# Loading the first expert key tiles and splitting two of them during the mixer phase, in the mixer's weight ring, with semaphores shared by both phases

A Trainium2 kernel in raw Bass, reviewed for correctness before it was run.

## The reference

~~~python
import math
import jax, jax.numpy as jnp
from jax import lax
import numpy as np
D_MODEL = 1024
BATCH = 1
SEQ = 512
DEPTH = 1
CHUNK = 64
QBLOCK = 128
PEER_BLOCK = 128
D_MIX = D_MODEL
SSD_WIDTH = D_MIX // 2
SSD_HEAD_DIM = 64
SSD_HEADS = SSD_WIDTH // SSD_HEAD_DIM
SSD_GROUPS = 2
SSD_HPG = SSD_HEADS // SSD_GROUPS
SSD_STATE = 128
SSD_CONV = 4
SSD_CONV_CH = SSD_WIDTH + 2 * SSD_GROUPS * SSD_STATE
DIFF_WIDTH = D_MIX - SSD_WIDTH
DIFF_HEAD_DIM = 64
DIFF_HEADS = DIFF_WIDTH // (2 * DIFF_HEAD_DIM)
ROPE_THETA = 10000.0
IN_WIDTH = SSD_WIDTH + SSD_CONV_CH + SSD_HEADS + 3 * DIFF_WIDTH
PEER_HEADS = 8
PEER_NKEYS = 128
PEER_EXPERTS = PEER_NKEYS * PEER_NKEYS
PEER_TOPK = 16
PEER_QDIM = 256
PEER_HALF = PEER_QDIM // 2
PLE_DIM = 256
EPS = 1e-6
kernel_name = "hybrid_ssd_diffattn_peer_block"
def rms_norm(x, g):
    xf = x.astype(jnp.float32)
    y = xf * lax.rsqrt(jnp.mean(xf * xf, axis=-1, keepdims=True) + EPS)
    return (y * g.astype(jnp.float32)).astype(x.dtype)
def causal_depthwise_conv(u, w, b):
    out = lax.conv_general_dilated(
        u, w[:, None, :].astype(u.dtype), window_strides=(1,),
        padding=[(w.shape[0] - 1, 0)],
        dimension_numbers=("NWC", "WIO", "NWC"),
        feature_group_count=u.shape[-1])
    return out + b.astype(u.dtype)
def ssd_mixer(z, xbc, dt_raw, conv_w, conv_b, dt_bias, a_log, d_skip, norm_g):
    b, L, _ = z.shape
    nc = L // CHUNK
    xbc = jax.nn.silu(causal_depthwise_conv(xbc, conv_w, conv_b))
    xs, bm, cm = jnp.split(xbc, [SSD_WIDTH, SSD_WIDTH + SSD_GROUPS * SSD_STATE], axis=-1)
    xs = xs.reshape(b, nc, CHUNK, SSD_GROUPS, SSD_HPG, SSD_HEAD_DIM)
    bm = bm.reshape(b, nc, CHUNK, SSD_GROUPS, SSD_STATE)
    cm = cm.reshape(b, nc, CHUNK, SSD_GROUPS, SSD_STATE)
    dt = jax.nn.softplus(dt_raw.astype(jnp.float32) + dt_bias.astype(jnp.float32))
    dt = dt.reshape(b, nc, CHUNK, SSD_GROUPS, SSD_HPG)
    a = -jnp.exp(a_log.astype(jnp.float32)).reshape(SSD_GROUPS, SSD_HPG)
    a_cs = jnp.cumsum(dt * a, axis=2)
    xdt = xs * dt[..., None]
    tri = jnp.tril(jnp.ones((CHUNK, CHUNK), dtype=bool))[:, :, None, None]
    seg = a_cs[:, :, :, None] - a_cs[:, :, None, :]
    lmat = jnp.exp(jnp.where(tri, seg, -jnp.inf))
    cb = jnp.einsum("bclgn,bcsgn->bclsg", cm, bm)
    y_diag = jnp.einsum("bclsg,bclsgr,bcsgrp->bclgrp", cb, lmat, xdt)
    decay_states = jnp.exp(a_cs[:, :, -1:] - a_cs)
    states = jnp.einsum("bclgn,bclgr,bclgrp->bcgrpn", bm, decay_states, xdt)
    chunk_decay = jnp.exp(a_cs[:, :, -1])
    def step(carry, inp):
        st, dec = inp
        return carry * dec[..., None, None] + st, carry
    init = jnp.zeros((b, SSD_GROUPS, SSD_HPG, SSD_HEAD_DIM, SSD_STATE), states.dtype)
    _, prev = lax.scan(step, init, (jnp.moveaxis(states, 1, 0), jnp.moveaxis(chunk_decay, 1, 0)))
    prev = jnp.moveaxis(prev, 0, 1)
    y_off = jnp.einsum("bclgn,bcgrpn,bclgr->bclgrp", cm, prev, jnp.exp(a_cs))
    y = y_diag + y_off + d_skip.reshape(SSD_GROUPS, SSD_HPG, 1) * xs
    y = y.reshape(b, L, SSD_WIDTH).astype(z.dtype)
    yg = (y * jax.nn.silu(z)).reshape(b, L, SSD_GROUPS, SSD_WIDTH // SSD_GROUPS)
    yg = rms_norm(yg, norm_g.reshape(SSD_GROUPS, -1))
    return yg.reshape(b, L, SSD_WIDTH)
def rope(x, cos, sin):
    half = x.shape[-1] // 2
    c = cos[:, :, None, None, :]
    s = sin[:, :, None, None, :]
    xf = x.astype(jnp.float32)
    x1, x2 = xf[..., :half], xf[..., half:]
    return jnp.concatenate([x1 * c - x2 * s, x2 * c + x1 * s], axis=-1).astype(x.dtype)
def diff_attention(q, k, v, positions, q_norm_g, k_norm_g, lam_vecs, out_norm_g, lam_init):
    b, L, _ = q.shape
    q = q.reshape(b, L, DIFF_HEADS, 2, DIFF_HEAD_DIM)
    k = k.reshape(b, L, DIFF_HEADS, 2, DIFF_HEAD_DIM)
    v = v.reshape(b, L, DIFF_HEADS, 2 * DIFF_HEAD_DIM)
    inv_freq = 1.0 / (ROPE_THETA ** (jnp.arange(0, DIFF_HEAD_DIM, 2, dtype=jnp.float32) / DIFF_HEAD_DIM))
    ang = positions[..., None].astype(jnp.float32) * inv_freq
    cos, sin = jnp.cos(ang), jnp.sin(ang)
    q = rope(rms_norm(q, q_norm_g), cos, sin)
    k = rope(rms_norm(k, k_norm_g), cos, sin)
    lv = lam_vecs.astype(jnp.float32)
    lam = jnp.exp(jnp.sum(lv[0] * lv[1])) - jnp.exp(jnp.sum(lv[2] * lv[3])) + lam_init
    scale = DIFF_HEAD_DIM ** -0.5
    outs = []
    for blk in range(L // QBLOCK):
        q0 = blk * QBLOCK
        kend = q0 + QBLOCK
        s = jnp.einsum("bqhcd,bkhcd->bhcqk", q[:, q0:kend], k[:, :kend]).astype(jnp.float32) * scale
        q_chunk = (q0 + jnp.arange(QBLOCK)) // CHUNK
        k_chunk = jnp.arange(kend) // CHUNK
        mask = k_chunk[None, :] <= q_chunk[:, None]
        probs = jax.nn.softmax(jnp.where(mask, s, -jnp.inf), axis=-1)
        attn = probs[:, :, 0] - lam * probs[:, :, 1]
        outs.append(jnp.einsum("bhqk,bkhe->bqhe", attn.astype(v.dtype), v[:, :kend]))
    o = jnp.concatenate(outs, axis=1)
    o = rms_norm(o, out_norm_g) * (1.0 - lam_init)
    return o.reshape(b, L, DIFF_WIDTH)
def peer_ffn(xn, wq, sub_k1, sub_k2, expert_u, expert_v):
    b, L, d = xn.shape
    xb = xn.reshape((b * L) // PEER_BLOCK, PEER_BLOCK, d)
    def block(xt):
        q = (xt @ wq).reshape(PEER_BLOCK, PEER_HEADS, 2, PEER_HALF)
        s1 = jnp.einsum("thd,kd->thk", q[:, :, 0], sub_k1).astype(jnp.float32)
        s2 = jnp.einsum("thd,kd->thk", q[:, :, 1], sub_k2).astype(jnp.float32)
        v1, i1 = lax.top_k(s1, PEER_TOPK)
        v2, i2 = lax.top_k(s2, PEER_TOPK)
        cand = (v1[..., :, None] + v2[..., None, :]).reshape(PEER_BLOCK, PEER_HEADS, PEER_TOPK * PEER_TOPK)
        cidx = (i1[..., :, None] * PEER_NKEYS + i2[..., None, :]).reshape(PEER_BLOCK, PEER_HEADS, PEER_TOPK * PEER_TOPK)
        top, pos = lax.top_k(cand, PEER_TOPK)
        eidx = jnp.take_along_axis(cidx, pos, axis=-1)
        g = jax.nn.softmax(top, axis=-1)
        u = expert_u[eidx]
        act = jax.nn.gelu(jnp.einsum("td,thkd->thk", xt, u), approximate=False)
        w = (act.astype(jnp.float32) * g).astype(xt.dtype)
        return jnp.einsum("thk,thkd->td", w, expert_v[eidx])
    return lax.map(block, xb).reshape(b, L, d)
def setup_inputs(seed: int = 0) -> dict:
    key = jax.random.key(seed)
    ks = jax.random.split(key, 32)
    def nrm(k, shape, scale):
        return jax.random.normal(k, shape, jnp.float32) * scale
    def gain(k, shape):
        return 1.0 + 0.05 * jax.random.normal(k, shape, jnp.float32)
    x = jax.random.normal(ks[0], (BATCH, SEQ, D_MODEL), jnp.float32)
    p = jax.random.normal(ks[1], (DEPTH, BATCH, SEQ, PLE_DIM), jnp.float32)
    offsets = jax.random.randint(ks[2], (BATCH, 1), 0, 64, dtype=jnp.int32) * CHUNK
    positions = (offsets + jnp.arange(SEQ, dtype=jnp.int32)[None, :]).astype(jnp.int32)
    dt = jnp.exp(jax.random.uniform(ks[3], (DEPTH, SSD_HEADS), jnp.float32)
                 * (math.log(0.1) - math.log(0.001)) + math.log(0.001))
    dt_bias = dt + jnp.log(-jnp.expm1(-dt))
    a_log = jnp.log(jax.random.uniform(ks[4], (DEPTH, SSD_HEADS), jnp.float32, 1.0, 16.0))
    return {
        "x": x,
        "p": p,
        "positions": positions,
        "norm_mix_g": gain(ks[5], (DEPTH, D_MODEL)),
        "w_in": nrm(ks[6], (DEPTH, D_MODEL, IN_WIDTH), D_MODEL ** -0.5),
        "conv_w": nrm(ks[7], (DEPTH, SSD_CONV, SSD_CONV_CH), SSD_CONV ** -0.5),
        "conv_b": nrm(ks[8], (DEPTH, SSD_CONV_CH), 0.02),
        "dt_bias": dt_bias,
        "a_log": a_log,
        "d_skip": gain(ks[9], (DEPTH, SSD_HEADS)),
        "ssd_norm_g": gain(ks[10], (DEPTH, SSD_WIDTH)),
        "q_norm_g": gain(ks[11], (DEPTH, DIFF_HEAD_DIM)),
        "k_norm_g": gain(ks[12], (DEPTH, DIFF_HEAD_DIM)),
        "lam_vecs": nrm(ks[13], (DEPTH, 4, DIFF_HEAD_DIM), 0.1),
        "diff_norm_g": gain(ks[14], (DEPTH, 2 * DIFF_HEAD_DIM)),
        "w_out": nrm(ks[15], (DEPTH, D_MIX, D_MODEL), D_MIX ** -0.5),
        "norm_ffn_g": gain(ks[16], (DEPTH, D_MODEL)),
        "peer_wq": nrm(ks[17], (DEPTH, D_MODEL, PEER_HEADS * PEER_QDIM), D_MODEL ** -0.5),
        "peer_k1": nrm(ks[18], (DEPTH, PEER_NKEYS, PEER_HALF), PEER_HALF ** -0.5),
        "peer_k2": nrm(ks[19], (DEPTH, PEER_NKEYS, PEER_HALF), PEER_HALF ** -0.5),
        "peer_u": nrm(ks[20], (DEPTH, PEER_EXPERTS, D_MODEL), D_MODEL ** -0.5),
        "peer_v": nrm(ks[21], (DEPTH, PEER_EXPERTS, D_MODEL), (PEER_HEADS * PEER_TOPK) ** -0.5),
        "ple_proj": nrm(ks[22], (DEPTH, PLE_DIM, D_MODEL), PLE_DIM ** -0.5),
        "ple_norm_g": gain(ks[23], (DEPTH, D_MODEL)),
        "ple_gate_norm_g": gain(ks[24], (DEPTH, D_MODEL)),
        "ple_gate_w": nrm(ks[25], (DEPTH, D_MODEL, D_MODEL), D_MODEL ** -0.5),
    }
def reference(x, p, positions, norm_mix_g, w_in, conv_w, conv_b, dt_bias, a_log, d_skip,
              ssd_norm_g, q_norm_g, k_norm_g, lam_vecs, diff_norm_g, w_out, norm_ffn_g,
              peer_wq, peer_k1, peer_k2, peer_u, peer_v, ple_proj, ple_norm_g,
              ple_gate_norm_g, ple_gate_w):
    h = x
    splits = np.cumsum([SSD_WIDTH, SSD_CONV_CH, SSD_HEADS, DIFF_WIDTH, DIFF_WIDTH]).tolist()
    for i in range(DEPTH):
        lam_init = 0.8 - 0.6 * math.exp(-0.3 * i)
        n = rms_norm(h, norm_mix_g[i])
        z, xbc, dt_raw, q, k, v = jnp.split(n @ w_in[i], splits, axis=-1)
        y_ssd = ssd_mixer(z, xbc, dt_raw, conv_w[i], conv_b[i], dt_bias[i], a_log[i],
                          d_skip[i], ssd_norm_g[i])
        y_diff = diff_attention(q, k, v, positions, q_norm_g[i], k_norm_g[i], lam_vecs[i],
                                diff_norm_g[i], lam_init)
        h = h + jnp.concatenate([y_ssd, y_diff], axis=-1) @ w_out[i]
        h = h + peer_ffn(rms_norm(h, norm_ffn_g[i]), peer_wq[i], peer_k1[i], peer_k2[i],
                         peer_u[i], peer_v[i])
        e = rms_norm(p[i] @ ple_proj[i], ple_norm_g[i])
        gate = jax.nn.sigmoid(rms_norm(h, ple_gate_norm_g[i]) @ ple_gate_w[i])
        h = h + gate * e
    return h
_drawn_inputs = setup_inputs
def setup_inputs(seed=0):
    import zlib
    import numpy as np
    out = dict(_drawn_inputs(seed))
    spreads = {}
    factors = {'conv_b': 3.936,
     'd_skip': 3.077,
     'q_norm_g': 2.685,
     'k_norm_g': 2.988,
     'lam_vecs': 8.0,
     'diff_norm_g': 2.814,
     'norm_ffn_g': 7.524,
     'ple_norm_g': 3.12,
     'ple_gate_norm_g': 7.892}
    for name, (base, spread) in spreads.items():
        noise = np.random.default_rng([zlib.crc32(name.encode()), seed]).standard_normal(out[name].shape)
        drawn = base * np.exp(spread * noise) if base else spread * noise
        out[name] = __import__('jax').numpy.asarray(drawn.astype(out[name].dtype))
    for name, factor in factors.items():
        out[name] = (out[name] * factor).astype(out[name].dtype)
    return out
~~~

## The kernel before

This version passed the check below.

Parts that the change does not touch are left out, as marked.

~~~python
import math
from contextlib import ExitStack
import numpy as np
import concourse.bass as bass
from concourse import mybir
F32 = mybir.dt.float32
F32R = mybir.dt.float32r
I32 = mybir.dt.int32
U32 = mybir.dt.uint32
ALU = mybir.AluOpType
ACT = mybir.ActivationFunctionType
AX = mybir.AxisListType
P = 128
T = 512
D = 1024
TB = T // P
DC = D // P
HD = 64
SSD_H, SSD_G, SSD_N, SSD_W = 8, 2, 128, 512
HPG = SSD_H // SSD_G
TAPS = 4
DIFF_H = 4
CHUNK = 64
XBC_C = 1024 // P
PH, NK, TOPK = 8, 128, 16
LISTS = 2 * PH
PAIRS = PH * TOPK
CAND = sum(TOPK // (i + 1) for i in range(TOPK))
FIRST = TOPK // 2
BLOCKS = ((0, 1, 0, 8), (1, 1, 0, 4), (2, 2, 0, 2), (4, 4, 0, 1),
          (0, 1, 8, 8), (1, 1, 4, 4), (2, 1, 2, 3), (3, 1, 2, 2), (4, 1, 1, 2), (5, 3, 1, 1), (8, 8, 0, 1))
CAND_FIRST = sum(ni * nj for _, ni, _, nj in BLOCKS[:4])
assert CAND_FIRST == sum(FIRST // (i + 1) for i in range(FIRST)) and CAND == sum(ni * nj for _, ni, _, nj in BLOCKS)
PLE = 256
PC = PLE // P
EPS = 1e-6
LAM_INIT = 0.2
OUT_SCALE = 1.0 - LAM_INIT
NEG = -1e30
LOWEST = -3.0e38
MAGIC = 12582912.0
PI2_A = 6.28125
PI2_B = 2029.0 / 2**20
PI2_C = 2 * math.pi - PI2_A - PI2_B
INV_2PI = 1.0 / (2 * math.pi)
K_ID, K_TRI, K_NEG, K_IOTA, K_URO, K_NRO, K_INV = 0, 128, 256, 384, 512, 640, 704
K_END = 736
R_DTB, R_ALOG, R_DSK, R_QG, R_KG, R_LAM, R_DG, R_SG = 0, 8, 16, 24, 88, 152, 408, 536
R_END = 1048
C_MIX, C_FFN, C_GATE, C_CW, C_CB = 0, 8, 16, 24, 56
C_END = 64
UR = 4
GT = 32
KB = 1024
STEP_TOK = 8
LOOP_A = 72
EXP_AT, TURN_AT = 64, 68
FIRST_GATHER = 12
DT = T - P
U_RING, U_AHEAD = 8, 4
DOTS_1, DOTS_T, DOTS_J = 3, 16, 12
SSD_ROOT_AT = 6
PIN_AT = (2, 3)
DOT_AT = (0, 1, 2, 3, 4, 6, 8, 9, 11, 12, 13, 14, 15, 16, 17, 18)
def reached(eng, sem, value):
# ... lines 66 to 81 left out
class Semaphores:
    def __init__(self, nc):
        self.nc, self.all = nc, []
    def __call__(self, name):
        self.all.append(self.nc.alloc_semaphore(name))
# ... lines 87 to 90 left out
class Weights:
    WIDTH = 256
    PIECE = 2
    def __init__(self, sb, new_sem, tag, count, raw=None, hi=None, lo=None, first_in_pieces=False):
        self.count, self.pieces = count, DC // self.PIECE if first_in_pieces else 1
        ring = lambda name, dtype: [t[:, i, :, :] for t in [sb(f"{tag}_w_{name}", [P, 2, DC, self.WIDTH], dtype)] for i in range(2)]
# ... lines 97 to 104 left out
    def unused(self, eng, n):
        eng.wait_ge(self.banks.done, self.banks.index[self.names[n]] + 1 - self.banks.skip)
    def cuts(self, n):
        return n // 2 + 1 + (self.pieces - 1 if n % 2 == 0 else 0)
    def load_first(self, sp, src):
        src = src.rearrange("p (c n) -> p c n", c=DC)
        for k in range(self.pieces):
            cs = slice(k * self.PIECE, (k + 1) * self.PIECE)
            sp.dma_start(self.raw[0][:, cs, :], src[:, cs, :]).then_inc(self.piece_loaded[k], 16)
    def cut_first(self, pool):
        for k in range(self.pieces):
            cs = slice(k * self.PIECE, (k + 1) * self.PIECE)
            pool.wait_ge(self.piece_loaded[k], 16)
            pool.tensor_scalar(self.hi[0][:, cs, :], self.raw[0][:, cs, :], 1.0, 1.0, ALU.mult, ALU.mult).then_inc(self.hi_ready[0], 1)
            pool.wait_ge(self.hi_ready[0], k + 1)
            pool.tensor_tensor(self.lo[0][:, cs, :], self.raw[0][:, cs, :], self.hi[0][:, cs, :].bitcast(F32), ALU.subtract)\
                .then_inc(self.lo_ready[0], 1)
    def load(self, sp, n, src):
        if n >= 2:
            sp.wait_ge(self.lo_ready[n % 2], self.cuts(n - 2))
        sp.dma_start(self.raw[n % 2], src.rearrange("p (c n) -> p c n", c=DC)).then_inc(self.loaded[n % 2], 16)
    def cut_one(self, pool, n):
        s = n % 2
        pool.wait_ge(self.loaded[s], 16 * (n // 2 + (self.pieces == 1 or s == 1)))
        if n >= 2:
            self.unused(pool, n - 2)
        pool.tensor_scalar(self.hi[s], self.raw[s], 1.0, 1.0, ALU.mult, ALU.mult).then_inc(self.hi_ready[s], 1)
        pool.wait_ge(self.hi_ready[s], self.cuts(n))
        pool.tensor_tensor(self.lo[s], self.raw[s], self.hi[s].bitcast(F32), ALU.subtract).then_inc(self.lo_ready[s], 1)
    def cut(self, pool):
        if self.pieces > 1:
# ... lines 136 to 138 left out
    def ready(self, pe, n):
        pe.wait_ge(self.lo_ready[n % 2], self.cuts(n))
        return self.hi[n % 2], self.lo[n % 2]
def product(pe, out, left, right, made=None, cut_in=None):
# ... lines 143 to 228 left out
def mixer_and_retrieval(nc, shared, io, h_dram, e_dram):
    h = shared["h"]
    con, cols = shared["con"], shared["cols"]
    hn_hi, hn_lo, scores, hn_at = (shared[k] for k in ("hn_hi", "hn_lo", "scores", "hn_at"))
    hn = (hn_hi, hn_lo)
    N_IN = 12
    N_PLE = N_IN
    N_OUT = N_PLE + 1
    N_Q = N_OUT + 4
    new_sem = Semaphores(nc)
    with ExitStack() as ctx:
        sb = lambda n, s, d=F32: ctx.enter_context(nc.sbuf_tensor(n, s, d))
        names = ["high_ready", "nT_ready", "x_again", "wdt_hi_ready", "wdt_lo_ready", "conv_done", "dtT_ready", "dtraw_done", "v_ready", "z_copied", "z_ready", "qkT_ready", "xs_ready",
                 "btok_ready", "ncs_ready", "decay_ready", "m_ready", "y_ready", "state_ready", "probs_ready",
                 "attnT_ready", "o_ready", "h_ready", "const_loaded", "dtw_loaded", "pe_tile", "act_line",
                 "dve_line", "sumsq_ready", "root_ready", "xn_ready", "sine_asked", "sine_ready",
                 "qksq_ready", "qksum_ready", "qkroot_ready", "qk_ready", "xbc_ready", "abs_ready", "edt_ready",
                 "dt_asked", "lam_asked", "lam_exp", "xdt_ready", "ecs_ready", "attn_ready", "bias_ready",
                 "fin_sq", "fin_sums", "fin_root", "mix_ready", "aexp_ready", "alog_go",
                 "hsq_ready", "hsum_ready", "hroot_ready", "hxn_ready", "hhigh_ready", "hn_ready", "qT_ready", "scores_ready",
                 "k_loaded", "gain_loaded", "h_stored", "row_ready", "con_loaded", "cols_loaded", "p_loaded", "pThi_ready", "pT_ready", "e_ready", "e_stored",
                 "scan_ready", "eps_set", "ssd_sums", "ssd_root", "early_sums", "early_root", "e_sums", "e_root"]
        sem = {n: new_sem("m_" + n) for n in names}
        x_loaded = [new_sem(f"m_x_loaded{t}") for t in range(TB)]
        psum = ctx.enter_context(nc.psum_tensor("m_psum", [P, 8, 512], F32))
        bank = Banks(psum, mixer_tiles(), sem, sem["pe_tile"])
        weights = Weights(sb, new_sem, "m", N_Q + LISTS // 2, first_in_pieces=True)
        weights.last_products(bank, [("xbc", 2 * n + 1) for n in range(XBC_C // 2)]
                              + [(name, half * TB + TB - 1) for name in "qkvz" for half in range(2)]
                              + [("e", 2 * TB - 1)] + [("h", n * TB + TB - 1) for n in range(4)]
                              + [("pq", 2 * n + 1) for n in range(LISTS // 2)])
        wdt = sb("m_wdt", [P, DC, SSD_H])
        wdt_hi = sb("m_wdt_hi", [P, DC, SSD_H], F32R)
        wdt_lo = sb("m_wdt_lo", [P, DC, SSD_H], F32R)
        rows = sb("m_rows", [P, R_END])
        qx_at = nc.sbuf_base
        nT_hi = sb("m_nT_hi", [P, DC, T], F32R)
        nT_lo = sb("m_nT_lo", [P, DC, T], F32R)
        nT = (nT_hi, nT_lo)
        qx = nc.alloc_sbuf_tensor_at("r_qx", [P, LISTS, T], F32, offset=qx_at)
        pT_hi = nc.alloc_sbuf_tensor_at("e_pT_hi", [P, PC, T], F32R, offset=qx_at)
        pT_lo = nc.alloc_sbuf_tensor_at("e_pT_lo", [P, PC, T], F32R, offset=qx_at + 4 * KB)
        pT = (pT_hi, pT_lo)
        pin = nc.alloc_sbuf_tensor_at("e_p", [P, TB, PLE], F32, offset=qx_at + 8 * KB)
        mix = h
        at = lambda n, s, kb: nc.alloc_sbuf_tensor_at(n, s, F32, offset=hn_at + kb * KB)
        zs = at("m_zs", [P, TB, SSD_W], 0)
        v = at("m_v", [P, TB, 512], 8)
# ... lines 277 to 315 left out
        X_DT, X_NA, X_DA, X_NCS, X_ECS, X_A, X_B, X_C = range(8)
# ... lines 317 to 323 left out
        def _(sp):
# ... lines 325 to 338 left out
            weights.load(sp, N_PLE, io["w_ple"])
            weights.load(sp, N_OUT, io["w_out"][0])
            for half in range(2):
                weights.unused(sp, N_IN - 1 - half)
            sp.dma_start(pin[:, :, :], io["p"].rearrange("(t p) d -> p t d", p=P)).then_inc(sem["p_loaded"], 16)
            weights.load(sp, N_OUT + 1, io["w_out"][1])
            weights.load(sp, N_OUT + 2, io["w_out"][2])
            def store_e(t):
                sp.wait_ge(sem["e_ready"], 4 * (t + 1))
                sp.dma_start(e_dram[t], e[:, t, :]).then_inc(sem["e_stored"], 16)
            for t in range(TB // 2):
                store_e(t)
# ... lines 351 to 353 left out
            sp.dma_start(keys, io["keys"].rearrange("p (a k) -> p a k", a=2)).then_inc(sem["k_loaded"], 16)
            sp.dma_start(gain, io["ffn_gain"]).then_inc(sem["gain_loaded"], 16)
            for t in range(TB // 2, TB):
                store_e(t)
            weights.load(sp, N_OUT + 3, io["w_out"][3])
            for n in range(2):
                weights.load(sp, N_Q + n, io["w_q"][n])
            sp.wait_ge(sem["h_ready"], 4 * TB)
            for t in range(TB):
                sp.dma_start(h_dram[t], h[:, t, :]).then_inc(sem["h_stored"], 16)
            for n in range(2, LISTS // 2):
                weights.load(sp, N_Q + n, io["w_q"][n])
            sp.wait_ge(sem["h_stored"], 16 * TB)
        @block.gpsimd
        def _(pool):
            weights.cut_first(pool)
            weights.cut_one(pool, 1)
            pool.wait_ge(sem["dtw_loaded"], 16)
            pool.tensor_copy(wdt_hi[:, :, :], wdt[:, :, :]).then_inc(sem["wdt_hi_ready"], 1)
            pool.wait_ge(sem["wdt_hi_ready"], 1)
            pool.tensor_tensor(wdt_lo[:, :, :], wdt[:, :, :], wdt_hi[:, :, :].bitcast(F32), ALU.subtract).then_inc(sem["wdt_lo_ready"], 1)
            for n in range(2, N_Q + LISTS // 2):
                weights.cut_one(pool, n)
        @block.tensor
        def _(pe):
            def tile_done(ins):
                ins.then_inc(sem["pe_tile"], 1)
            pe.wait_ge(sem["con_loaded"], 16)
            turn_blocks(pe, bank, "xT", sem["xn_ready"], 1, lambda t, c: mix[:, t, c * P:(c + 1) * P], ident)
            for c in range(XBC_C):
                w = weights.ready(pe, c // 2) if c else (weights.hi[0], weights.lo[0])
                out = bank.take(pe, "xbc", c)
                tile_done(product(pe, out, lambda part, d: w[part][:, d, (c % 2) * P:(c % 2 + 1) * P], lambda part, d: nT[part][:, d, :],
                                  made=(sem["nT_ready"], 0) if c == 0 else None, cut_in=weights.lo_ready[0] if c == 0 else None))
            pe.wait_ge(sem["wdt_lo_ready"], 1)
            out = bank.take(pe, "dtT", 0)
            wd = (wdt_hi, wdt_lo)
            tile_done(product(pe, out[0:SSD_H, :], lambda part, d: wd[part][:, d, :], lambda part, d: nT[part][:, d, :]))
            def project(n, name, half, t):
                w = weights.ready(pe, n)
                out = bank.take(pe, name, half * TB + t)[:, 0:256]
                tile_done(product(pe, out, lambda part, d: nT[part][:, d, t * P:(t + 1) * P], lambda part, d: w[part][:, d, :]))
# ... lines 396 to 522 left out
            pe.wait_ge(sem["k_loaded"], 16)
            pe.wait_ge(sem["qT_ready"], LISTS)
            for i in range(TB * LISTS // 4):
                t, f0 = i // 4, (i % 4) * 4
# ... lines 527 to 531 left out
        def _(act):
# ... lines 533 to 611 left out
            for i in range(len(units) + 2):
# ... lines 613 to 640 left out
                if 0 <= j < PC:
                    me.did(act.copy(pT_hi[:, j, :], bank.filled(act, "pT", j)), sem["pThi_ready"])
                elif PC <= j < PC + TB:
                    take_layer_input(j - PC)
# ... lines 645 to 648 left out
            for c in range(DC):
                src = bank.filled(act, "yT", c)
                me.did(act.copy(nT_hi[:, c, :], src), sem["high_ready"])
            act.wait_ge(sem["e_sums"], 1)
            me.did(act.activation(rootq[:, 24:28], rstdq[:, 24:28], ACT.Sqrt, scale=1.0 / D, bias=eps), sem["e_root"])
            for i in range(4 * TB):
                n, t = i // TB, i % TB
                act.wait_ge(sem["h_ready"], i + 1)
                me.did(act.activation(xn(t)[:, n * 256:(n + 1) * 256], h[:, t, n * 256:(n + 1) * 256], ACT.Square, accum_out=hsq[:, t, n:n + 1]), sem["hsq_ready"])
                if n == 3:
                    act.wait_ge(sem["hsum_ready"], t + 1)
                    me.did(act.activation(hst[:, 2, t:t + 1], hst[:, 0, t:t + 1], ACT.Sqrt, scale=1.0 / D, bias=eps), sem["hroot_ready"])
            for c in range(DC):
                src = bank.filled(act, "hnT", c)
                me.did(act.activation(hn_hi[:, c, :], src, ACT.Copy, scale=col(cols, C_FFN + c)), sem["hhigh_ready"])
            weights.unused(act, N_Q - 1)
            for f in range(LISTS):
                src = bank.filled(act, "pq", f)
                me.did(act.copy(qx[:, f, :], src), sem["qT_ready"])
        @block.vector
        def _(dve):
            me = Line(dve, sem["dve_line"])
            def step(ins, s=None):
                me.did(ins, s)
                me.settle()
            dve.memset(eps, EPS).then_inc(sem["eps_set"], 1)
            dve.memset(eps_out, EPS / OUT_SCALE ** 2).then_inc(sem["eps_set"], 1)
            for t in range(TB):
                dve.wait_ge(x_loaded[t], 16)
                dve.wait_ge(sem["root_ready"], t + 1)
                step(dve.reciprocal(col(rstd, t), col(root, t)))
                me.did(dve.tensor_scalar(mix[:, t, :], x_in[:, t, :], col(rstd, t), None, ALU.mult), sem["xn_ready"])
            dve.wait_ge(sem["cols_loaded"], 16)
            for c in range(DC):
                dve.wait_ge(sem["high_ready"], c + 1)
                me.did(dve.scalar_tensor_tensor(nT_lo[:, c, :], bank.at("xT", c), col(cols, C_MIX + c), nT_hi[:, c, :].bitcast(F32), ALU.mult, ALU.subtract),
                       sem["nT_ready"])
            dve.wait_ge(sem["con_loaded"], 16)
# ... lines 687 to 692 left out
            step(dve.tensor_scalar(A2, A1, MAGIC, None, ALU.add))
            step(dve.tensor_scalar(A1, A2, MAGIC, None, ALU.subtract))
            for part in (PI2_A, PI2_B, PI2_C):
                step(dve.scalar_tensor_tensor(A0, A1, -part, A0, ALU.mult, ALU.add))
# ... lines 697 to 720 left out
            DT = lambda i: dts[:, i, :, :]
# ... lines 722 to 889 left out
            for c in range(DC):
                dve.wait_ge(sem["hhigh_ready"], c + 1)
                me.did(dve.scalar_tensor_tensor(hn_lo[:, c, :], bank.at("hnT", c), col(cols, C_FFN + c), hn_hi[:, c, :].bitcast(F32),
                                                ALU.mult, ALU.subtract), sem["hn_ready"])
            dve.wait_ge(sem["gain_loaded"], 16)
            dve.wait_ge(sem["h_stored"], 16 * TB)
            me.did(dve.tensor_tensor(h[:, TB - 1, :], xn(0), gain, ALU.mult), sem["row_ready"])
            for i in range(TB * LISTS // 4):
                src = bank.filled(dve, "ps", i)
                me.did(dve.tensor_copy(scores[:, i // 4, (i % 4) * 4:(i % 4) * 4 + 4, :], src.rearrange("p (l k) -> p l k", k=NK)),
                       sem["scores_ready"])
    new_sem.free()
def experts_and_embedding(nc, shared, io, act_dram, gate_dram, h_dram, e_dram, out):
    con, hn_hi, hn_lo, scores, h = (shared[k] for k in ("con", "hn_hi", "hn_lo", "scores", "h"))
    hn_row = h[:, TB - 1, :]
    OPS = 5 * LISTS + 3 + 2 * len(BLOCKS) + 5 * PH + 2 + 6 + 4
    n_steps = NK
    turns = n_steps // UR
    n_body = DT // (8 * STEP_TOK)
    LOOP_C = LOOP_A + 8 * n_body
    OUTS = 2 * (TB - 1)
    new_sem = Semaphores(nc)
    with ExitStack() as ctx:
        sb = lambda n, s, d=F32: ctx.enter_context(nc.sbuf_tensor(n, s, d))
        S = lambda n: new_sem("s_" + n)
        ring = lambda n, k: [S(f"{n}{i}") for i in range(k)]
        tile_loaded, hi_ready, lo_ready, tile_used, act_ready, act_stored = (
            ring(n, UR) for n in ("tile_loaded", "hi_ready", "lo_ready", "tile_used", "act_ready", "act_stored"))
        spread_ready, gates_summed, gates_copied = (ring(n, 2) for n in ("spread_ready", "gates_summed", "gates_copied"))
        gates_stored = ring("gates_stored", 2)
        row_loaded, dotted = ring("row_loaded", U_RING), ring("dotted", U_RING)
        rows_known, dots_ready, w0_gelu = S("rows_known"), S("dots_ready"), S("w0_gelu")
        dve_line, hn_copied = S("dve_line"), S("hn_copied")
        exp_ready, found_ready, all_turned, ids_ready = (S(n) for n in ("exp_ready", "found_ready", "all_turned", "ids_ready"))
        in_loaded, wg_ready, whi_ready, wlo_ready = (ring(n, 2) for n in ("in_loaded", "wg_ready", "whi_ready", "wlo_ready"))
        vrow_loaded, vrow_added = ring("vrow_loaded", UR), ring("vrow_added", UR)
        h0_loaded, h_loaded, h_added = S("h0_loaded"), S("h_loaded"), S("h_added")
        psum = ctx.enter_context(nc.psum_tensor("s_psum", [P, 8, 512], F32))
        psU = psum[:, 0:2, 0:DT]
        psG = psum[:, 2:4, :].rearrange("p a (n k) -> p a n k", k=P)
        hn_dot = psum[:, 4:6, :].rearrange("p a n -> p (a n)")
        turned = [psum[:, bank, 0:DT] for bank in (2, 6, 3)]
        iota_ps = psum[:, 6, DT:512]
        outs = [psum[:, o, :] for o in (2, 3, 6, 7, 0, 1)]
        more_at = nc.sbuf_base
        more_row = sb("s_more_row", [P, 1, D])
        raw_at = nc.sbuf_base
        raw = sb("s_raw", [P, UR, D])
        hi = sb("s_hi", [P, UR, D], F32R)
        lo_at = nc.sbuf_base
        lo = sb("s_lo", [P, UR, D], F32R)
        acts = sb("s_acts", [P, UR, DT])
        w_at = nc.sbuf_base
        w_hi = sb("s_whi", [P, 2, UR, DT], F32R)
        w_lo = sb("s_wlo", [P, 2, UR, DT], F32R)
        late_rows = nc.alloc_sbuf_tensor_at("s_late_rows", [P, U_RING - TB, D], F32, offset=w_at + UR * DT * 4)
        rows = [h[:, s, :] for s in range(TB - 1)] + [more_row[:, 0, :]] + [late_rows[:, s, :] for s in range(U_RING - TB)]
        gtile_at = nc.sbuf_base
        gtile = sb("s_gtile", [P, 2, NK, GT])
        work = gtile[:, :, :, :].rearrange("p a i t -> p a (i t)")
        match = [work[:, 0, 0:PH * FIRST * n].rearrange("p (h k c) -> p h k c", h=PH, k=FIRST) for n in (CAND_FIRST, CAND)]
        after_match = work[:, 0, PH * FIRST * CAND:]
        top = after_match[:, 0:PAIRS].rearrange("p (h k) -> p h k", h=PH)
        idi = after_match[:, 2 * PAIRS:4 * PAIRS].rearrange("p (j n) -> p j n", j=2).bitcast(I32)
        expert = psum[:, 2, 3 * PAIRS:4 * PAIRS].bitcast(I32)
        cut = {}
        at = 0
        for name, n in (("s_cur", LISTS * NK), ("best", LISTS * TOPK), ("bestf", LISTS * TOPK)):
            cut[name] = work[:, 1, at:at + n]
            at += n
# ... lines 960 to 963 left out
        assert PAIRS * 4 <= 512 and PH * CAND <= 512 and P <= 512 - DT
        s_cur = cut["s_cur"].rearrange("p (l k) -> p l k", l=LISTS)
        best, bestf = (cut[n].rearrange("p (l k) -> p l k", l=LISTS) for n in ("best", "bestf"))
        cand = [cut[f"cand{a}"].rearrange("p (h c) -> p h c", h=PH) for a in range(2)]
        cid = cut["cid"].rearrange("p (h c) -> p h c", h=PH)
# ... lines 969 to 987 left out
        W = [P, DC, Weights.WIDTH]
# ... lines 989 to 1002 left out
        E = lambda n: new_sem("e_" + n)
# ... lines 1004 to 1015 left out
        def _(sp):
            def store_acts(step, s, turn):
                sp.wait_ge(act_ready[s], turn)
                sp.dma_start(act_dram[step], acts[:, s, :]).then_inc(act_stored[s], 16)
            def load_values(g):
                for s in range(UR):
                    sp.wait_ge(lo_ready[s], g + turns)
                    sp.dma_start(raw[:, s, :], io["v_t"][g * UR + s]).then_inc(tile_loaded[s], 16)
                    if isinstance(g, int) and g == 0:
                        store_acts(n_steps - UR + s, s, turns)
            def load_weights(g, par, used):
                reached(sp, wlo_ready[par], used)
                sp.dma_start(a_in[:, par, :, :], act_dram[bass.ds(g * UR, UR)].rearrange("i p t -> p i t")).then_inc(in_loaded[par], 16)
                sp.dma_start(g_in[:, par, :, :, :], gate_dram[:, :, bass.ds(g * UR, UR), :].rearrange("g p i t -> p g i t")).then_inc(in_loaded[par], 16)
            for s in range(UR):
                sp.dma_start(raw[:, s, :], io["u_t"][s]).then_inc(tile_loaded[s], 16)
            def load_scores(it, s):
                sp.wait_ge(lo_ready[s], it)
                sp.dma_start(raw[:, s, :], io["u_t"][it * UR + s]).then_inc(tile_loaded[s], 16)
                store_acts(it * UR + (s - UR), s, it)
            with sp.Fori(1, turns - 1) as it:
                for s in range(UR):
                    load_scores(it, s)
            load_scores(turns - 1, 0)
            load_scores(turns - 1, 1)
            for tile in range(2):
                sp.wait_ge(gates_stored[tile], 16 * n_body)
            for s in range(UR):
                sp.wait_ge(act_stored[s], 16)
            load_weights(0, 0, 0)
            load_scores(turns - 1, 2)
            load_scores(turns - 1, 3)
            load_values(0)
            for s in range(UR):
                sp.wait_ge(act_stored[s], 16 * 2)
            load_weights(1, 1, 0)
            for s in range(UR):
                sp.wait_ge(act_stored[s], 16 * turns)
            sp.wait_ge(dots_ready, 1)
            sp.dma_start(h[:, 0, :], h_dram[0]).then_inc(h0_loaded, 16)
            load_values(1)
            for t in range(1, TB):
                sp.dma_start(h[:, t, :], h_dram[t]).then_inc(h_loaded, 16)
            with sp.Fori(1, turns // 2) as i:
                load_weights(2 * i, 0, i)
# ... lines 1061 to 1066 left out
            g_weights.load(sp, 1, io["w_gate"][1])
            sp.dma_start(e[:, :, :], e_dram.rearrange("t p d -> p t d")).then_inc(sem["e_loaded"], 16)
            sp.dma_start(gain[:, :], io["ple_gain"]).then_inc(sem["gain_loaded"], 16)
            for n in range(2, 4):
# ... lines 1071 to 1077 left out
        def _(pool):
            pair_no = 0
            def low_part(n):
                s, it = n % UR, n // UR
                pool.wait_ge(hi_ready[s], it + 1)
                reached(pool, tile_used[s], it)
                pool.tensor_tensor(lo[:, s, :], raw[:, s, :], hi[:, s, :].bitcast(F32), ALU.subtract).then_inc(lo_ready[s], 1)
            def gather():
                nonlocal pair_no
                c, s = pair_no, pair_no % U_RING
                if c == 0:
                    pool.wait_ge(rows_known, 2)
                reached(pool, dotted[s], c // U_RING)
                pool.indirect_dma_start(rows[s], None, io["u_rows"], bass.IndirectOffsetOnAxis(ap=u_row[:, c:c + 1], axis=0),
                                        bounds_check=NK * NK - 1).then_inc(row_loaded[s], 16)
                pair_no += 1
            def due(n):
                in_a, in_b = DOTS_1 + (TB - 1) * DOTS_T, DOTS_J * n_body
                for start, end, before, count in ((FIRST_GATHER, EXP_AT, 0, in_a), (LOOP_A, LOOP_C, in_a, in_b),
                                                  (LOOP_C, n_steps, in_a + in_b, PAIRS - in_a - in_b)):
                    if n < end:
                        return before + max(0, min(count, (n - start + U_AHEAD) * count // (end - start)))
            for n in range(n_steps):
                low_part(n)
                while pair_no < due(n):
                    gather()
            assert pair_no == PAIRS
            for n in range(n_steps):
                k, g = n % UR, n // UR
                if k < UR - 1:
                    low_part(n_steps + n)
                if n == 0:
                    for tile in range(2):
                        pool.wait_ge(gates_stored[tile], 16 * n_body)
                reached(pool, vrow_added[k], g)
                pool.indirect_dma_start(vrows[:, k, :], None, v_rows, bass.IndirectOffsetOnAxis(ap=v_row[:, n:n + 1], axis=0),
# ... lines 1114 to 1120 left out
        def _(pe):
            def score(it, s):
                def add(uu, d, hh, start=False, stop=False):
                    return pe.matmul(psU[:, s % 2, :], uu[:, s, d * P:(d + 1) * P], hh[:, d, P:T], start=start, stop=stop)
                pe.wait_ge(hi_ready[s], it + 1)
                reached(pe, act_ready[(s + 2) % UR], it + (1 if s >= 2 else 0))
                for d in range(DC):
                    add(hi, d, hn_hi, start=(d == 0))
                    add(hi, d, hn_lo)
                pe.wait_ge(lo_ready[s], it + 1)
                for d in range(DC):
                    last = add(lo, d, hn_hi, stop=(d == DC - 1))
                last.then_inc(tile_used[s], 1)
            for s in range(UR):
                score(0, s)
# ... lines 1136 to 1163 left out
            def sum_values(g, par, turn, first=False, final=False):
# ... lines 1165 to 1167 left out
                if first:
                    pe.wait_ge(whi_ready[par], turn)
                    pe.wait_ge(hi_ready[0], g + (turns + 1))
                    for o in range(OUTS):
                        add(o, 0, w_hi, hi, start=True)
                    pe.wait_ge(lo_ready[0], g + (turns + 1))
                    for o in range(OUTS):
                        add(o, 0, w_hi, lo)
                    pe.wait_ge(wlo_ready[par], turn)
                    for o in range(OUTS):
                        last = add(o, 0, w_lo, hi)
                    last.then_inc(tile_used[0], 1)
                else:
                    pe.wait_ge(wlo_ready[par], turn)
                for s in range(first, UR):
                    pe.wait_ge(lo_ready[s], g + (turns + 1))
                    for o in range(OUTS):
                        add(o, s, w_hi, hi)
# ... lines 1186 to 1189 left out
                    if not (final and s == UR - 1):
                        last.then_inc(tile_used[s], 1)
            for half in range(2):
                pe.wait_ge(gates_copied[half], 8 * n_body)
            for s in range(UR - 2, UR):
                pe.wait_ge(act_ready[s], turns)
            sum_values(0, 0, 1, first=True)
            sum_values(1, 1, 1)
# ... lines 1198 to 1209 left out
                    last.then_inc(sem["pe_tile"], 1)
        @block.scalar
        def _(act):
            def split(it, s):
                act.wait_ge(tile_loaded[s], 16 * it + 16)
                reached(act, tile_used[s], it)
                reached(act, lo_ready[s], it)
                act.copy(hi[:, s, :], raw[:, s, :]).then_inc(hi_ready[s], 1)
            def gelu(it, s):
                act.wait_ge(tile_used[s], it + 1)
                reached(act, act_stored[s], 16 * it)
                act.activation(acts[:, s, :], psU[:, s % 2, :], ACT.Gelu).then_inc(act_ready[s], 1)
            split(0, 0)
            split(0, 1)
            for s in range(UR):
                split((s + 2) // UR, (s + 2) % UR)
                gelu(0, s)
            with act.Fori(1, EXP_AT // UR) as it:
                for s in range(UR):
                    split(it + (s + 2) // UR, (s + 2) % UR)
                    gelu(it, s)
            act.wait_ge(dve_line, TB * OPS)
            act.activation(found[:, :, 2, :], found[:, :, 2, :], ACT.Exp).then_inc(exp_ready, 1)
            with act.Fori(EXP_AT // UR, LOOP_A // UR) as it:
                for s in range(UR):
                    split(it + (s + 2) // UR, (s + 2) % UR)
                    gelu(it, s)
            def steps(j):
                for k in range(8):
                    tile = k // 4
                    split(2 * j + (LOOP_A // UR + (k + 2) // UR), (k + 2) % UR)
                    if k % 4 == 0:
                        reached(act, gates_stored[tile], 16 * j)
                    for half in range(2):
                        act.wait_ge(gates_summed[half], 8 * j + k + 1)
                        t0 = (k % 4) * STEP_TOK + half * 4
                        act.copy(gtile[:, tile, :, t0:t0 + 4].rearrange("p i t -> p t i"), psG[:, half, :, :]).then_inc(gates_copied[half], 1)
                    gelu(2 * j + (LOOP_A // UR + k // UR), k % UR)
                    if k % 4 == 3:
                        act.wait_ge(gates_copied[1], 8 * j + k + 1)
                        act.dma_start(gate_dram[2 * j + tile], gtile[:, tile, :, :]).then_inc(gates_stored[tile], 16)
            steps(0)
            with act.Fori(1, n_body) as j:
# ... lines 1253 to 1257 left out
            def high_weights(par, turn, used):
                reached(act, tile_used[UR - 1], used)
                act.wait_ge(wg_ready[par], turn)
                act.copy(w_hi[:, par, :, :], a_in[:, par, :, :]).then_inc(whi_ready[par], 1)
            def high_values(g, par, turn, final=False):
                split(g + turns, 2)
# ... lines 1264 to 1300 left out
        def _(dve):
# ... lines 1302 to 1425 left out
            assert c == c0
            def weights(par, turn):
                dve.wait_ge(in_loaded[par], 32 * turn)
                a4 = a_in[:, par, :, :].rearrange("p i (g t) -> p i g t", t=GT)
                dve.tensor_tensor(a4, a4, g_in[:, par, :, :, :].rearrange("p g i t -> p i g t"), ALU.mult).then_inc(wg_ready[par], 1)
            def low_weights(par, turn):
                dve.wait_ge(whi_ready[par], turn)
                dve.tensor_tensor(w_lo[:, par, :, :], a_in[:, par, :, :], w_hi[:, par, :, :].bitcast(F32), ALU.subtract).then_inc(wlo_ready[par], 1)
            first_ones = PAIRS - c0 - 3
            for c in range(c0, PAIRS):
# ... lines 1436 to 1455 left out
            def low_values(g):
                dve.wait_ge(hi_ready[UR - 1], g + (turns + 1))
                dve.wait_ge(tile_used[UR - 1], g + turns)
                dve.tensor_tensor(lo[:, UR - 1, :], raw[:, UR - 1, :], hi[:, UR - 1, :].bitcast(F32), ALU.subtract).then_inc(lo_ready[UR - 1], 1)
            def group(g, par, turn, final=False):
                if not final:
# ... lines 1462 to 1501 left out
            for i in range(4 * TB):
# ... lines 1503 to 1507 left out
                me.did(dve.tensor_tensor(h[:, t, cs], h[:, t, cs], gate[:, i, :], ALU.add), sem["added"])
    new_sem.free()
def block_kernel(nc, io, out):
    act_dram = nc.dram_tensor("act_scratch", [NK, P, DT], F32, kind="Internal").ap()
    gate_dram = nc.dram_tensor("gate_scratch", [DT // GT, P, NK, GT], F32, kind="Internal").ap()
    h_dram = nc.dram_tensor("h_scratch", [TB, P, D], F32, kind="Internal").ap()
    e_dram = nc.dram_tensor("e_scratch", [TB, P, D], F32, kind="Internal").ap()
    with ExitStack() as ctx:
        sb = lambda c, n, s, d=F32: c.enter_context(nc.sbuf_tensor(n, s, d))
        shared = {"h": sb(ctx, "h", [P, TB, D]), "con": sb(ctx, "con", [P, K_END]), "cols": sb(ctx, "cols", [P, C_END]),
                  "e_rstd": sb(ctx, "e_rstd", [P, 2 * TB])}
        shared["hn_at"] = nc.sbuf_base
        shared["hn_hi"] = sb(ctx, "hn_hi", [P, DC, T], F32R)
        shared["hn_lo"] = sb(ctx, "hn_lo", [P, DC, T], F32R)
        shared["scores"] = sb(ctx, "scores", [P, TB, LISTS, NK])
        mixer_and_retrieval(nc, shared, io, h_dram, e_dram)
        experts_and_embedding(nc, shared, io, act_dram, gate_dram, h_dram, e_dram, out)
def constants():
    con = np.zeros((P, K_END), np.float32)
    i = np.arange(P)
    con[:, K_ID:K_ID + P] = i[:, None] == i[None, :]
    con[:, K_TRI:K_TRI + P] = i[:, None] <= i[None, :]
    con[:, K_NEG:K_NEG + P] = np.where(i[:, None] > i[None, :], NEG, 0.0)
    con[:, K_IOTA:K_IOTA + P] = i[None, :]
    con[:, K_URO:K_URO + P] = i[None, :] < CHUNK
    con[:, K_NRO:K_NRO + CHUNK] = NEG
    con[:, K_INV:K_INV + HD // 2] = 1.0 / (10000.0 ** (np.arange(0, HD, 2) / HD)).astype(np.float32)
    return con
def by_feature(g):
# ... lines 1537 to 1541 left out
def kernel(**inputs):
# ... lines 1543 to 1573 left out
    io = {k[3:]: nc.dram_tensor(k, v.shape, mybir.dt.from_np(v.dtype), kind="ExternalInput").ap() for k, v in arrays.items()}
    out = nc.dram_tensor("out_h", (T, D), F32, kind="ExternalOutput").ap()
# ... lines 1576 to 1579 left out
~~~

## The change

The expert phase began with four DMA loads and two high/low splits. The change starts those loads at the end of the mixer phase, as each weight-ring slot becomes free, and has ScalarE and GpSimd split tiles 0 and 1 there. The mixer's 48 KB weight ring and the experts' `raw`, `hi` and `lo` are placed at the same addresses, so the data is already in position. `tile_loaded`, `hi_ready` and `lo_ready` are allocated before both phases so that their counts carry over.

~~~diff
--- before.py
+++ after.py
@@ -49,8 +49,9 @@
 R_END = 1048
 C_MIX, C_FFN, C_GATE, C_CW, C_CB = 0, 8, 16, 24, 56
 C_END = 64
 UR = 4
+U_FIRST = 2
 GT = 32
 KB = 1024
 STEP_TOK = 8
 LOOP_A = 72
@@ -251,9 +252,13 @@
         sem = {n: new_sem("m_" + n) for n in names}
         x_loaded = [new_sem(f"m_x_loaded{t}") for t in range(TB)]
         psum = ctx.enter_context(nc.psum_tensor("m_psum", [P, 8, 512], F32))
         bank = Banks(psum, mixer_tiles(), sem, sem["pe_tile"])
+        ring_at = nc.sbuf_base
         weights = Weights(sb, new_sem, "m", N_Q + LISTS // 2, first_in_pieces=True)
+        u_raw, u_hi, u_lo = (nc.alloc_sbuf_tensor_at(f"u_{n}", [P, UR, D], d, offset=ring_at + 16 * KB * i)
+                             for i, (n, d) in enumerate((("raw", F32), ("hi", F32R), ("lo", F32R))))
+        tile_loaded, hi_ready, lo_ready = (shared[k] for k in ("tile_loaded", "hi_ready", "lo_ready"))
         weights.last_products(bank, [("xbc", 2 * n + 1) for n in range(XBC_C // 2)]
                               + [(name, half * TB + TB - 1) for name in "qkvz" for half in range(2)]
                               + [("e", 2 * TB - 1)] + [("h", n * TB + TB - 1) for n in range(4)]
                               + [("pq", 2 * n + 1) for n in range(LISTS // 2)])
@@ -362,8 +367,12 @@
             for t in range(TB):
                 sp.dma_start(h_dram[t], h[:, t, :]).then_inc(sem["h_stored"], 16)
             for n in range(2, LISTS // 2):
                 weights.load(sp, N_Q + n, io["w_q"][n])
+            for n in range(N_Q + LISTS // 2 - 2, N_Q + LISTS // 2):
+                sp.wait_ge(weights.lo_ready[n % 2], weights.cuts(n))
+                for s in (2 * (n % 2), 2 * (n % 2) + 1):
+                    sp.dma_start(u_raw[:, s, :], io["u_t"][s]).then_inc(tile_loaded[s], 16)
             sp.wait_ge(sem["h_stored"], 16 * TB)
         @block.gpsimd
         def _(pool):
             weights.cut_first(pool)
@@ -373,8 +382,11 @@
             pool.wait_ge(sem["wdt_hi_ready"], 1)
             pool.tensor_tensor(wdt_lo[:, :, :], wdt[:, :, :], wdt_hi[:, :, :].bitcast(F32), ALU.subtract).then_inc(sem["wdt_lo_ready"], 1)
             for n in range(2, N_Q + LISTS // 2):
                 weights.cut_one(pool, n)
+            for s in range(U_FIRST):
+                pool.wait_ge(hi_ready[s], 1)
+                pool.tensor_tensor(u_lo[:, s, :], u_raw[:, s, :], u_hi[:, s, :].bitcast(F32), ALU.subtract).then_inc(lo_ready[s], 1)
         @block.tensor
         def _(pe):
             def tile_done(ins):
                 ins.then_inc(sem["pe_tile"], 1)
@@ -664,8 +676,11 @@
             weights.unused(act, N_Q - 1)
             for f in range(LISTS):
                 src = bank.filled(act, "pq", f)
                 me.did(act.copy(qx[:, f, :], src), sem["qT_ready"])
+            for s in range(U_FIRST):
+                act.wait_ge(tile_loaded[s], 16)
+                act.copy(u_hi[:, s, :], u_raw[:, s, :]).then_inc(hi_ready[s], 1)
         @block.vector
         def _(dve):
             me = Line(dve, sem["dve_line"])
             def step(ins, s=None):
@@ -898,24 +913,23 @@
                 src = bank.filled(dve, "ps", i)
                 me.did(dve.tensor_copy(scores[:, i // 4, (i % 4) * 4:(i % 4) * 4 + 4, :], src.rearrange("p (l k) -> p l k", k=NK)),
                        sem["scores_ready"])
     new_sem.free()
-def experts_and_embedding(nc, shared, io, act_dram, gate_dram, h_dram, e_dram, out):
+def experts_and_embedding(nc, new_sem, shared, io, act_dram, gate_dram, h_dram, e_dram, out):
     con, hn_hi, hn_lo, scores, h = (shared[k] for k in ("con", "hn_hi", "hn_lo", "scores", "h"))
     hn_row = h[:, TB - 1, :]
     OPS = 5 * LISTS + 3 + 2 * len(BLOCKS) + 5 * PH + 2 + 6 + 4
     n_steps = NK
     turns = n_steps // UR
     n_body = DT // (8 * STEP_TOK)
     LOOP_C = LOOP_A + 8 * n_body
     OUTS = 2 * (TB - 1)
-    new_sem = Semaphores(nc)
     with ExitStack() as ctx:
         sb = lambda n, s, d=F32: ctx.enter_context(nc.sbuf_tensor(n, s, d))
         S = lambda n: new_sem("s_" + n)
         ring = lambda n, k: [S(f"{n}{i}") for i in range(k)]
-        tile_loaded, hi_ready, lo_ready, tile_used, act_ready, act_stored = (
-            ring(n, UR) for n in ("tile_loaded", "hi_ready", "lo_ready", "tile_used", "act_ready", "act_stored"))
+        tile_loaded, hi_ready, lo_ready = (shared[k] for k in ("tile_loaded", "hi_ready", "lo_ready"))
+        tile_used, act_ready, act_stored = (ring(n, UR) for n in ("tile_used", "act_ready", "act_stored"))
         spread_ready, gates_summed, gates_copied = (ring(n, 2) for n in ("spread_ready", "gates_summed", "gates_copied"))
         gates_stored = ring("gates_stored", 2)
         row_loaded, dotted = ring("row_loaded", U_RING), ring("dotted", U_RING)
         rows_known, dots_ready, w0_gelu = S("rows_known"), S("dots_ready"), S("w0_gelu")
@@ -930,15 +944,15 @@
         hn_dot = psum[:, 4:6, :].rearrange("p a n -> p (a n)")
         turned = [psum[:, bank, 0:DT] for bank in (2, 6, 3)]
         iota_ps = psum[:, 6, DT:512]
         outs = [psum[:, o, :] for o in (2, 3, 6, 7, 0, 1)]
-        more_at = nc.sbuf_base
-        more_row = sb("s_more_row", [P, 1, D])
         raw_at = nc.sbuf_base
         raw = sb("s_raw", [P, UR, D])
         hi = sb("s_hi", [P, UR, D], F32R)
         lo_at = nc.sbuf_base
         lo = sb("s_lo", [P, UR, D], F32R)
+        more_at = nc.sbuf_base
+        more_row = sb("s_more_row", [P, 1, D])
         acts = sb("s_acts", [P, UR, DT])
         w_at = nc.sbuf_base
         w_hi = sb("s_whi", [P, 2, UR, DT], F32R)
         w_lo = sb("s_wlo", [P, 2, UR, DT], F32R)
@@ -1026,10 +1040,8 @@
             def load_weights(g, par, used):
                 reached(sp, wlo_ready[par], used)
                 sp.dma_start(a_in[:, par, :, :], act_dram[bass.ds(g * UR, UR)].rearrange("i p t -> p i t")).then_inc(in_loaded[par], 16)
                 sp.dma_start(g_in[:, par, :, :, :], gate_dram[:, :, bass.ds(g * UR, UR), :].rearrange("g p i t -> p g i t")).then_inc(in_loaded[par], 16)
-            for s in range(UR):
-                sp.dma_start(raw[:, s, :], io["u_t"][s]).then_inc(tile_loaded[s], 16)
             def load_scores(it, s):
                 sp.wait_ge(lo_ready[s], it)
                 sp.dma_start(raw[:, s, :], io["u_t"][it * UR + s]).then_inc(tile_loaded[s], 16)
                 store_acts(it * UR + (s - UR), s, it)
@@ -1097,9 +1109,10 @@
                                                   (LOOP_C, n_steps, in_a + in_b, PAIRS - in_a - in_b)):
                     if n < end:
                         return before + max(0, min(count, (n - start + U_AHEAD) * count // (end - start)))
             for n in range(n_steps):
-                low_part(n)
+                if n >= U_FIRST:
+                    low_part(n)
                 while pair_no < due(n):
                     gather()
             assert pair_no == PAIRS
             for n in range(n_steps):
@@ -1218,10 +1231,8 @@
             def gelu(it, s):
                 act.wait_ge(tile_used[s], it + 1)
                 reached(act, act_stored[s], 16 * it)
                 act.activation(acts[:, s, :], psU[:, s % 2, :], ACT.Gelu).then_inc(act_ready[s], 1)
-            split(0, 0)
-            split(0, 1)
             for s in range(UR):
                 split((s + 2) // UR, (s + 2) % UR)
                 gelu(0, s)
             with act.Fori(1, EXP_AT // UR) as it:
@@ -1519,10 +1530,13 @@
         shared["hn_at"] = nc.sbuf_base
         shared["hn_hi"] = sb(ctx, "hn_hi", [P, DC, T], F32R)
         shared["hn_lo"] = sb(ctx, "hn_lo", [P, DC, T], F32R)
         shared["scores"] = sb(ctx, "scores", [P, TB, LISTS, NK])
+        of_experts = Semaphores(nc)
+        for name in ("tile_loaded", "hi_ready", "lo_ready"):
+            shared[name] = [of_experts(f"s_{name}{i}") for i in range(UR)]
         mixer_and_retrieval(nc, shared, io, h_dram, e_dram)
-        experts_and_embedding(nc, shared, io, act_dram, gate_dram, h_dram, e_dram, out)
+        experts_and_embedding(nc, of_experts, shared, io, act_dram, gate_dram, h_dram, e_dram, out)
 def constants():
     con = np.zeros((P, K_END), np.float32)
     i = np.arange(P)
     con[:, K_ID:K_ID + P] = i[:, None] == i[None, :]
~~~

## The check

The check is the build for the chip, then a run in the instruction-level simulator with its race detector on. The run must end, and the outputs must be finite and agree with the reference within bounds. The ways it can end:

A. it passes
B. a data race: two accesses to the same memory (SBUF, PSUM or DRAM) that nothing orders, a PSUM bank conflict among them
C. a semaphore race: a wait that different increments can meet, or an increment or clear that is not ordered with a wait and can change what the wait sees
D. deadlock or hang: instructions wait on each other for ever, whether the build finds the cycle, the simulator stops, or the run times out
E. NaN or inf turns up in an output or on the way
F. wrong values: finite, but they differ from the reference by more than the check allows
G. a read of memory that was never written or still holds another tile's data, or an access out of bounds
H. the build refuses the kernel: no space, an operand or instruction that the hardware rules do not allow, or a check of the builder such as low-precision accumulation
I. the chip stops the program with an error

## The review, before the run

**Addresses.** `ring_at = nc.sbuf_base` is read before any mixer SBUF tensor is allocated. `raw_at` is read before any expert tensor, after the mixer's `ExitStack` has unwound, so both sit just past `scores`. Each weight ring is 2·8·256·4 B = 16 KB, and `[P, UR, D]` is 4·1024·4 B = 16 KB. `u_raw`, `u_hi` and `u_lo` at +0, +16 and +32 KB therefore match `s_raw`, `s_hi` and `s_lo`. Tiles 0 and 1 occupy ring slot 0, and tiles 2 and 3 occupy slot 1. This assumes the omitted constructor lines allocate raw, hi, lo in that order.

**DMA into `u_raw`.** `N_Q` is 17, so the loop runs n = 23, 24.
- n = 23 waits for `lo_ready[1]` ≥ 12. The odd cuts 1..23 give exactly 12. Tiles 2 and 3 then overwrite slot 1.
- n = 24 waits for 12+1+3 = 16. Four first pieces plus even cuts 2..24 give 16. Tiles 0 and 1 then overwrite slot 0.
- The low cut is the last reader of `raw` and follows the high cut, so both readers have finished.

**`u_hi[0:2]`, formerly `weights.hi[0]`.** The last reader is PE in the product for n = 24, `pq` 14 and 15. ACT has passed `bank.filled(act, "pq", f)` for f = 15 before its new copies. It also waits `tile_loaded[s]` ≥ 16. The Trainium skill (DMA: Bandwidth & Descriptors) says only the full 16 means that all data has landed. Safe.

**`u_lo[0:2]`, formerly `weights.lo[0]`.** Pool waits `hi_ready[s]` ≥ 1, which follows ACT's wait on PE. The raw data is ordered through the same chain. Safe.

**Phase crossing.** The mixer has no wait of its own for tiles 2 and 3. Their semaphores belong to `of_experts`, so the mixer's `new_sem.free()` does not include them. ACT's `split(0, 2)` and `split(0, 3)` still wait for 16. Nothing in the visible early expert code writes slots 2 and 3 of `raw` before those splits have read them.

**Counts in the experts.**
- ACT's removed `split(0,0)` and `split(0,1)` are replaced one for one by the mixer copies. `split(1,0)` then waits `tile_loaded[0]` ≥ 32, which SP's `load_scores(1, 0)` supplies after `lo_ready[0]` ≥ 1.
- Pool skips only n = 0, 1. `low_part(4)` waits `hi_ready[0]` ≥ 2, which is correct. `gather()` scheduling stays outside the new `if`.
- PE's `score(0, s)` finds `hi_ready` and `lo_ready` at 1 for s = 0, 1. Values-phase thresholds are unchanged.

**Deadlock.** SP waits for Pool's last cuts, and those wait for earlier PE products. ACT waits for PE's `pq` 15 and SP's DMAs; Pool waits for ACT. None of the PE, SP or cut work depends on the added ACT or Pool tail, so there is no cycle.

**Semaphore supply.** The mixer's visible allocations come to roughly 95, plus 12, below the 256 on the core, of which some are reserved. The experts use the same total as before, and `free()` on the passed object releases the shared ones too.

**Numerics.** The copy to F32R and the subtraction are the same operations on the same engines as before.

**Least trusted place.** `more_row` moves from before `raw` to after `lo`. `raw_at` and `lo_at` drop by 4 KB, `more_at` rises by 48 KB, and `w_at` and everything after it stay put. Omitted lines may place late tensors at these bases. A tensor at `more_at` larger than 4 KB used to spill into `raw` and would now spill into `acts`. One larger than 16 KB at `lo_at` would now reach `more_row`. A `[P, D]` gain row fits `more_at` exactly, and `[P, 4, D]` or weight-slot tensors fit the other bases, so natural uses survive.

A smaller doubt is that `s_hi`, `s_lo` and `s_raw` are read before being written under their own names. The bytes have been written through the `u_` names, and address-based tracking accepts that.

Chances: A 0.74, B 0.06, C 0.03, D 0.03, E 0.01, F 0.05, G 0.04, H 0.03, I 0.01.

Forecast: A

## The result

The version read memory that it had not written, or went out of bounds.

~~~text
RuntimeError: Attempt to read data for sbuf tensor s_hi (id: 55) accessed memory that's potentially conflicting with
  - u_hi_50 (line 258, 
~~~

## The repair

A later version passed the same check. Against the failing version:

~~~diff
--- before.py
+++ after.py
@@ -251,18 +251,19 @@
                  "scan_ready", "eps_set", "ssd_sums", "ssd_root", "early_sums", "early_root", "e_sums", "e_root"]
         sem = {n: new_sem("m_" + n) for n in names}
         x_loaded = [new_sem(f"m_x_loaded{t}") for t in range(TB)]
         psum = ctx.enter_context(nc.psum_tensor("m_psum", [P, 8, 512], F32))
         bank = Banks(psum, mixer_tiles(), sem, sem["pe_tile"])
         ring_at = nc.sbuf_base
         weights = Weights(sb, new_sem, "m", N_Q + LISTS // 2, first_in_pieces=True)
         u_raw, u_hi, u_lo = (nc.alloc_sbuf_tensor_at(f"u_{n}", [P, UR, D], d, offset=ring_at + 16 * KB * i)
                              for i, (n, d) in enumerate((("raw", F32), ("hi", F32R), ("lo", F32R))))
+        shared["raw"], shared["hi"], shared["lo"], shared["ring_at"] = u_raw, u_hi, u_lo, ring_at
         tile_loaded, hi_ready, lo_ready = (shared[k] for k in ("tile_loaded", "hi_ready", "lo_ready"))
         weights.last_products(bank, [("xbc", 2 * n + 1) for n in range(XBC_C // 2)]
                               + [(name, half * TB + TB - 1) for name in "qkvz" for half in range(2)]
                               + [("e", 2 * TB - 1)] + [("h", n * TB + TB - 1) for n in range(4)]
                               + [("pq", 2 * n + 1) for n in range(LISTS // 2)])
         wdt = sb("m_wdt", [P, DC, SSD_H])
         wdt_hi = sb("m_wdt_hi", [P, DC, SSD_H], F32R)
         wdt_lo = sb("m_wdt_lo", [P, DC, SSD_H], F32R)
         rows = sb("m_rows", [P, R_END])
@@ -940,22 +941,22 @@
         h0_loaded, h_loaded, h_added = S("h0_loaded"), S("h_loaded"), S("h_added")
         psum = ctx.enter_context(nc.psum_tensor("s_psum", [P, 8, 512], F32))
         psU = psum[:, 0:2, 0:DT]
         psG = psum[:, 2:4, :].rearrange("p a (n k) -> p a n k", k=P)
         hn_dot = psum[:, 4:6, :].rearrange("p a n -> p (a n)")
         turned = [psum[:, bank, 0:DT] for bank in (2, 6, 3)]
         iota_ps = psum[:, 6, DT:512]
         outs = [psum[:, o, :] for o in (2, 3, 6, 7, 0, 1)]
         raw_at = nc.sbuf_base
-        raw = sb("s_raw", [P, UR, D])
-        hi = sb("s_hi", [P, UR, D], F32R)
-        lo_at = nc.sbuf_base
-        lo = sb("s_lo", [P, UR, D], F32R)
+        lo_at = raw_at + 2 * UR * D * 4
+        sb("s_tiles", [P, 3 * UR * D])
+        raw, hi, lo = (shared[k] for k in ("raw", "hi", "lo"))
+        assert raw_at == shared["ring_at"]
         more_at = nc.sbuf_base
         more_row = sb("s_more_row", [P, 1, D])
         acts = sb("s_acts", [P, UR, DT])
         w_at = nc.sbuf_base
         w_hi = sb("s_whi", [P, 2, UR, DT], F32R)
         w_lo = sb("s_wlo", [P, 2, UR, DT], F32R)
         late_rows = nc.alloc_sbuf_tensor_at("s_late_rows", [P, U_RING - TB, D], F32, offset=w_at + UR * DT * 4)
         rows = [h[:, s, :] for s in range(TB - 1)] + [more_row[:, 0, :]] + [late_rows[:, s, :] for s in range(U_RING - TB)]
         gtile_at = nc.sbuf_base
~~~

## Which parts matter

Each of these was run through the same check:

- only the part of the repair at lines 260 to 260 (from `tile_loaded, hi_ready, lo_ready = (shared[k] for k in ("tile_loaded", `) of the failing version: read memory that it had not written, or went out of bounds, as before

## Why

**The fault.** The change writes tiles through one set of tensors and reads them through another set at the same addresses. The mixer places `u_raw`, `u_hi` and `u_lo` with `nc.alloc_sbuf_tensor_at(f"u_{n}", [P, UR, D], d, offset=ring_at + 16 * KB * i)`. This is line 258 of the failing version, the line the message names. The expert phase still declares its own tensors: `raw = sb("s_raw", [P, UR, D])`, `hi = sb("s_hi", [P, UR, D], F32R)` and `lo = sb("s_lo", [P, UR, D], F32R)`.

**The order of events.**
- At the end of the mixer, SP loads four tiles into `u_raw`.
- ScalarE writes tiles 0 and 1 with `act.copy(u_hi[:, s, :], u_raw[:, s, :]).then_inc(hi_ready[s], 1)`.
- GpSimd writes `u_lo` for the same two tiles.
- In the expert phase, `split(0, 0)`, `split(0, 1)` and the first two `low_part` calls are gone. In the printed code nothing writes `s_hi[:, 0, :]` or `s_lo[:, 0, :]` before PE reads them.
- `score(0, 0)` passes `pe.wait_ge(hi_ready[s], it + 1)`, because the mixer's copy raised that semaphore to 1. Its first matmul then reads `s_hi`.

The simulator keeps a record of which tensor the bytes belong to. For these bytes the message names `u_hi`, and the read under `s_hi` is refused. The message is cut off and does not show the reading instruction. That it is `score(0, 0)` is read from the code: GpSimd's `low_part` reads `hi` only from tile 2 on, after ScalarE has written that tile under `s_hi`.

The same mismatch exists for the other two tensors. `split(0, 2)` and `split(0, 3)` read `s_raw`, which was loaded as `u_raw`, and PE reads `s_lo` for tiles 0 and 1. The run stopped at `s_hi`, so refusals there are not shown.

**The repair.** The effective lines are `raw, hi, lo = (shared[k] for k in ("raw", "hi", "lo"))` together with the removal of the three `s_` declarations. Every printed read of `raw`, `hi` and `lo` in the expert phase now uses the tensor that was written. The added line `shared["raw"], shared["hi"], shared["lo"], shared["ring_at"] = u_raw, u_hi, u_lo, ring_at` hands the tensors over. Run alone, it failed as before, since the expert phase still read through its own tensors.

`sb("s_tiles", [P, 3 * UR * D])` reserves the 48 KB so that `more_row` and later tensors do not land on the tiles. Nothing in the printed code accesses it. `lo_at = raw_at + 2 * UR * D * 4` keeps the old value, 32 KB above `raw_at`. The `assert` guards the premise that both phases start at the same address, and it held in the passing run. No version that keeps the new reads and drops one of these lines was run.

The printed repair changes no instruction, wait or address. It therefore gives the simulator the right owner for the bytes and does not cure a wrong transfer. The move of `more_row`, the semaphore sharing and the count changes are untouched by it and passed.

**Not settled.** The evidence does not show whether the simulator objects because `u_hi` is still allocated or because `s_hi` was never written under its own name.

## On a chip

Only the checker appears to object: the addresses coincide, the three shared semaphore rings order the writes before the reads, and a version with the same instructions and addresses passed. This rests on the code and the repair run; nothing was run on a chip.

## The review in hindsight

The review found the very condition that failed and dismissed it in its last doubt: "The bytes have been written through the `u_` names, and address-based tracking accepts that." No line of code was given for that claim. The simulator refuses a read of bytes that still belong to an earlier tensor, so equal addresses were not enough.

The code showed the contrast before any run. The other tensors that the printed code is seen to carry from the mixer to the experts in SBUF each travel as one tensor through `shared`, among them `h`, `con`, `hn_hi`, `hn_lo` and `scores`. The change shared the semaphores that way but not the tiles. The place given least trust, the move of `more_row`, stayed as it was in the passing version. The work on addresses, semaphore counts and ordering holds up; it argued that the right bytes were there, which is not what the simulator's ownership check tested. G was given 0.04.

## What to carry to other kernels

When a load or a split moves into an earlier phase, check that the later phase reads through the same tensor object that was written, not through a new one at the same offset. A proof of equal addresses and correct semaphore waits does not satisfy a simulator that tracks which tensor owns the bytes. Pass the tensor across, reserve its space in the later phase, and assert that the two bases agree.
